# Two-layer trunk: forgetting attention, dilated attention, gated per-layer embeddings, final norm

A Trainium2 kernel in Tile, and a series of changes to it. Each change is traced through the code, then its result is given.

The kernel runs 512 tokens of width 1,024 through a forgetting-attention layer and a dilated-attention layer, each followed by a gated addition of projected per-layer embeddings. Weights pass through `Stream`, which loads granules into three `wraw` slots and splits each into a rounded high part and a remainder in five `whi`/`wlo` slots, so that three matmuls per product keep precision. `token_rows` and `feature_rows` accumulate in PSUM banks taken by tag, and evacuation closures run on ScalarE and VectorE while `side` and `chain` interleave transposes and attention steps. The up-projections go to the DRAM tiles `up_dram` and return in `load_up`; from the output of the first attention on, tokens are kept in residue order, column 128r + i holding token 4i + r. Data dependencies, slot releases and semaphores are generated from the traced accesses of each tile.

## The inputs

The reference program's inputs, by name, type and shape:

~~~text
x: float32 [1, 512, 1024]
p: float32 [2, 1, 512, 256]
fox_norm: float32 [1, 1024]
fox_w_in: float32 [1, 1024, 4112]
fox_b_f: float32 [1, 16]
fox_w_out: float32 [1, 1024, 1024]
dil_norm: float32 [1, 1024]
dil_w_in: float32 [1, 1024, 10240]
dil_w_out: float32 [1, 1024, 1024]
ple_w_up: float32 [2, 256, 1024]
ple_w_gate: float32 [2, 1024, 1024]
final_norm: float32 [1024]
~~~

## The kernel

This version passes the check below. Parts that the changes do not touch are left out, as marked.

~~~python
from collections import deque
from contextlib import ExitStack
import concourse.bass as bass
import concourse.tile as tile
from concourse import mybir
from concourse._compat import with_exitstack
F32 = mybir.dt.float32
F32R = mybir.dt.float32r
I32 = mybir.dt.int32
AF = mybir.ActivationFunctionType
OP = mybir.AluOpType
PS = bass.MemoryType.PSUM
P, T, D, KT, NB = 128, 512, 1024, 8, 4
C = 512
BIG = 1e30
EPS = 1e-6
def f32(ap):
    return ap.bitcast(F32)
@with_exitstack
def trunk_kernel(ctx, tc, x, p, fox_norm, fox_w_in, fox_b_f, fox_w_out, dil_norm, dil_w_in,
                 dil_w_out, ple_w_up, ple_w_gate, final_norm, out):
    nc = tc.nc
    PE, ACT, DVE, POOL, SP = nc.tensor, nc.scalar, nc.vector, nc.gpsimd, nc.sync
    base = ctx.enter_context(tc.tile_pool(name="base", bufs=1))
    ps = ctx.enter_context(tc.tile_pool(name="ps", bufs=1, space=PS))
    dram = ctx.enter_context(tc.tile_pool(name="dram", bufs=1, space=bass.MemoryType.DRAM))
    uid = [0]
    def nm(s):
        uid[0] += 1
        return f"{s}_{uid[0]}"
    def bank(i):
        return ps.tile([P, 512], F32, tag=f"bank{i}", bufs=1, name=nm("ps"))
    class Stream:
        RAW, SPLIT, AHEAD, EARLY = 3, 5, 3, 1
        def __init__(self):
            self.items, self.raw, self.parts = [], {}, {}
            self.nd = self.ns = self.nu = 0
        def add(self, w, k0, nk, c0, cw, pad=0):
            self.items.append((w, k0, nk, c0, cw, pad))
            return len(self.items) - 1
        def _load(self, i):
            w, k0, nk, c0, cw, pad = self.items[i]
            t = base.tile([P, nk, pad or cw], F32, tag="wraw", bufs=self.RAW, name=nm("wraw"))
            if pad:
                POOL.memset(t, 0.0)
            src = w[k0 * P:(k0 + nk) * P, c0:c0 + cw].rearrange("(k p) c -> p k c", p=P)
            if i == 0:
                for k in range(nk):
                    self.before[k]()
                    SP.dma_start(t[:, k, :], src[:, k, :])
            else:
                SP.dma_start(t[:, :, :cw], src)
            self.raw[i] = t
        def _split(self, i):
            self._part(i, slice(None))
            self.raw.pop(i)
        def _part(self, i, k):
            t = self.raw[i]
            if i not in self.parts:
                self.parts[i] = tuple(base.tile(list(t.shape), F32R, tag=n, bufs=self.SPLIT, name=nm(n))
                                      for n in ("whi", "wlo"))
            hi, lo = self.parts[i]
            ACT.activation(hi[:, k], t[:, k], AF.Copy)
            DVE.tensor_tensor(lo[:, k], t[:, k], f32(hi)[:, k], OP.subtract)
        def first(self, k):
            self._part(0, slice(k, k + 1))
            if k == 1:
                self.raw.pop(0)
                self.ns = 1
        def pair(self, ia, ib, pool):
# ... lines 71 to 76 left out
            def split(src, n):
                hi = base.tile([P, KT, P], F32R, tag="whi", bufs=self.SPLIT, name=nm("whi"))
                lo = base.tile([P, KT, P], F32R, tag="wlo", bufs=self.SPLIT, name=nm("wlo"))
                ACT.activation(hi[:, :n], src, AF.Copy)
                DVE.tensor_tensor(lo[:, :n], src, f32(hi[:, :n]), OP.subtract)
                return [(hi[:, i:i + 4], lo[:, i:i + 4]) for i in range(0, n, 4)]
            a11, a12 = split(ra, KT)
            s1, s2 = (pool.tile([P, KT, P], F32, tag=f"ws{i}", bufs=1, name=nm("ws")) for i in range(2))
# ... lines 85 to 92 left out
        def quad(self, i0, pool):
# ... lines 94 to 98 left out
            def split(src):
                hi = base.tile([P, 4, 256], F32R, tag="whi", bufs=self.SPLIT, name=nm("whi"))
                lo = base.tile([P, 4, 256], F32R, tag="wlo", bufs=self.SPLIT, name=nm("wlo"))
                ACT.activation(hi, src, AF.Copy)
                DVE.tensor_tensor(lo, src, f32(hi), OP.subtract)
                return hi, lo
            def temp(i):
                return pool.tile([P, 4, 256], F32, tag=f"ws{i}", bufs=1, name=nm("ws"))
# ... lines 107 to 118 left out
            yield split(a22)
            self.prefetch(i0 + 6)
            DVE.tensor_tensor(s2, a12, s2, OP.subtract)
            self.prefetch(i0 + 7)
            yield split(s2)
        def prefetch(self, n):
            while self.nd < min(n, len(self.items)):
                self._load(self.nd)
                self.nd += 1
        def get(self, i):
            assert i == self.nu, (i, self.nu)
            self.nu += 1
            e = i + 1 + self.EARLY
            while self.ns < min(e, len(self.items)) and self.ns not in paired:
                self.prefetch(self.ns + 1)
                self._split(self.ns)
                self.ns += 1
            self.prefetch(i + 1 + self.AHEAD)
            return self.parts.pop(i)
    ws = Stream()
    paired = set()
    fw, dw = fox_w_in[0], dil_w_in[0]
    def tok_granules(w, c0, nk=KT):
        return [ws.add(w, k, 2, c0, 512) for k in range(0, nk, 2)]
    def feat_granule(w, c0):
        return ws.add(w, 0, KT, c0, P)
    g_up0 = [ws.add(ple_w_up[0], 0, 2, c * 512, 512) for c in range(2)]
    g_v = [tok_granules(fw, 2048)]
    g_f = ws.add(fw, 0, KT, 4096, 16, pad=P)
    g_v.append(tok_granules(fw, 2560))
    g_q, g_k, g_z = [], [], []
    for i in range(8):
        g_q.append(feat_granule(fw, i * P))
        g_k.append(feat_granule(fw, 1024 + i * P))
        g_z.append(feat_granule(fw, 3072 + i * P))
    g_fo = [tok_granules(fox_w_out[0], c * 512) for c in range(2)]
    g_g0 = [tok_granules(ple_w_gate[0], c * 512) for c in range(2)]
    g_up1 = [ws.add(ple_w_up[1], 0, 2, c * 512, 512) for c in range(2)]
    QUADS = ((0, 2), (1, 1), (1, 2))
    g_dv, g_dq, g_dk, g_dz = {}, {}, {}, {}
# ... lines 159 to 179 left out
        def __init__(self):
            self.q, self.t, self.gens = deque(), 0, deque()
        def push(self, fn, lag=0):
            self.q.append((self.t + lag, fn))
        def tick(self, n=1.0):
            self.t += 1
            while self.q and self.q[0][0] <= self.t:
                self.q.popleft()[1]()
        def flush(self):
            while self.q:
                self.q.popleft()[1]()
    side = Side()
    chain = deque()
    def step(n=1):
        for _ in range(n):
            while chain:
                try:
                    next(chain[0])
                    break
                except StopIteration:
                    chain.popleft()
    def drive(main, steps=1, at={}):
        for i, _ in enumerate(main):
            side.tick()
            step(steps if isinstance(steps, int) else steps[i])
            if i in at:
                at[i]()
    def finish():
        while chain:
            step()
    tok = [0, 1, 2, 3]
    def token_rows(act, granules, lhs, evac, group=1, nk=KT, halves=False):
        tiles = [None] * NB
        assert not halves or group >= len(granules)
        ng = len(granules)
        for g0 in range(0, ng, group):
            parts = {}
            for b in range(NB):
                if tiles[b] is None:
                    tiles[b] = bank(tok[b])
                end = g0 + group >= ng
                cols = ((0, 256), (256, 512)) if halves and b == NB - 1 and end else ((0, 512),)
                for c0, c1 in cols:
                    for gi in range(g0, min(g0 + group, ng)):
                        if gi not in parts:
                            parts[gi] = ws.get(granules[gi])
                        wh, wl = parts[gi]
                        if gi == 0 and c0 > 0:
                            tiles[b] = rotate(tr)
                        o = tiles[b][:, c0:c1]
                        for kk in range(2):
                            k = 2 * gi + kk
                            xh, xl = lhs(act[0], k, b), lhs(act[1], k, b)
                            first, last = k == 0, k == nk - 1
                            PE.matmul(o, xh, wh[:, kk, c0:c1], start=first, stop=False)
                            PE.matmul(o, xh, wl[:, kk, c0:c1], start=False, stop=False)
                            PE.matmul(o, xl, wh[:, kk, c0:c1], start=False, stop=last)
                        if gi == ng - 1:
                            if len(cols) > 1:
                                evac(b, o, c0, c1)
                            else:
                                evac(b, o)
                        yield
    def blk(a, k, b):
        return a[:, k, b * P:(b + 1) * P]
    def rows(t):
        return t.rearrange("(i r) d -> r i d", r=4)
    mm, tr = [0, 1], [4, 5]
    def rotate(banks):
        banks.append(banks.pop(0))
        return bank(banks[-1])
    def feature_rows(act, granule, evac):
        wh, wl = ws.get(granule)
        t = rotate(mm)
        for k in range(KT):
            xh, xl = act[0][:, k, :], act[1][:, k, :]
            PE.matmul(t, wh[:, k, :], xh, start=(k == 0), stop=False)
            PE.matmul(t, wh[:, k, :], xl, start=False, stop=False)
            PE.matmul(t, wl[:, k, :], xh, start=False, stop=(k == KT - 1))
            if k % 2 == 1:
                if k == KT - 1:
                    evac(t)
                yield
    def pair_rows(xb, ia, ib, pool, dst_a, dst_b):
        a11, a12, a22, s1, s2, s3, s4 = ws.pair(ia, ib, pool)
        b1, b2, b3, b4 = (rotate(mm)[:, :256] for _ in range(4))
        p1, u2, u4 = (pool.tile([P, 256], F32, tag=f"sum{i}", bufs=1, name=nm("sum")) for i in range(3))
        def product(o, a, b, first, last):
            for k in range(4):
                ah, al, bh, bl = a[0][:, k, :], a[1][:, k, :], b[0][:, k, :], b[1][:, k, :]
                PE.matmul(o, ah, bh, start=(first and k == 0), stop=False, skip_group_check=not first)
                PE.matmul(o, ah, bl, start=False, stop=False, skip_group_check=not first)
                PE.matmul(o, al, bh, start=False, stop=(last and k == 3), skip_group_check=not first)
        def add(dst, bank_, other):
            d, v = dst
            last["sum"] = DVE.tensor_tensor(d, v(bank_), v(other), OP.add)
# ... lines 276 to 297 left out
        yield
    def quad_rows(xb, i0, pool, temps, v):
        combos = ws.quad(i0, pool)
        ready = deque()
        b1, b2, b3, b4 = (rotate(mm) for _ in range(4))
        p1, u2, u4 = temps
        def dst(cols, h):
            return v[:, 2 * h:2 * h + 2, 256 * cols:256 * cols + 256]
        def halves(t):
            return t.rearrange("p (r c) -> p r c", r=2)
        def product(o, n, first):
            while len(ready) < 5:
                c = next(combos, None)
                if c is None:
                    break
                ready.append(c)
            wh, wl = ready.popleft()
            for r in range(2):
                oo = o[:, r * 256:(r + 1) * 256]
                for k in range(4):
                    xh, xl = (a[:, k, r * P:(r + 1) * P] for a in xb[n])
                    PE.matmul(oo, xh, wh[:, k, :], start=first and r == 0 and k == 0, stop=False,
                              skip_group_check=True)
                    PE.matmul(oo, xh, wl[:, k, :], start=False, stop=False, skip_group_check=True)
                    PE.matmul(oo, xl, wh[:, k, :], start=False, stop=(k == 3), skip_group_check=True)
        product(b1, "11", True)
        ACT.activation(p1, b1, AF.Copy)
        yield
        product(b2, "t2", True)
        DVE.tensor_tensor(u2, b2, p1, OP.add)
        yield
        product(b4, "t1", True)
        DVE.tensor_tensor(u4, b4, u2, OP.add)
        yield
        product(b3, "t3", True)
        DVE.tensor_tensor(dst(1, 1), halves(b3), halves(u4), OP.add)
        yield
        product(b1, "21", False)
        ACT.activation(dst(0, 0), halves(b1), AF.Copy)
        yield
        product(b3, "t4", False)
        DVE.tensor_tensor(dst(1, 0), halves(b3), halves(u2), OP.add)
        yield
        product(b4, "22", False)
        DVE.tensor_tensor(dst(0, 1), halves(b4), halves(u2), OP.add)
        yield
    last = {}
    def split_out(hi, lo, src):
        last["act"] = ACT.activation(hi, src, AF.Copy)
        DVE.tensor_tensor(lo, src, f32(hi), OP.subtract)
    ident = base.tile([P, P], F32, name="ident")
    def consts():
        POOL.memset(ident, 0.0)
        POOL.affine_select(out=ident, in_=ident, compare_op=OP.not_equal, fill=1.0, base=0,
                           pattern=[[-1, P]], channel_multiplier=1)
    def act_pair(name):
        hi = base.tile([P, KT, T], F32R, tag="acthi", bufs=2, name=nm(name))
        lo = base.tile([P, KT, T], F32R, tag="actlo", bufs=2, name=nm(name))
        return hi, lo
    def transpose_to(act, k0, b, src):
        t = rotate(tr)
        for i in range(4):
            PE.transpose(t[:, i * P:(i + 1) * P], src[:, i * P:(i + 1) * P], ident)
        tv = t.rearrange("p (k n) -> p k n", k=4)
        split_out(act[0][:, k0:k0 + 4, b * P:(b + 1) * P],
                  act[1][:, k0:k0 + 4, b * P:(b + 1) * P], tv)
    def load_gain(g, pool, name):
        t = pool.tile([P, D], F32, tag="gain", bufs=1, name=nm(name))
        SP.dma_start(t, bass.AP(tensor=g.tensor, offset=g.offset, ap=[[0, P], [1, D]]))
        return t
    def rstd_of(pool, ss):
        w = pool.tile([P, 5], F32, tag="rstd", bufs=4, name=nm("rstd"))
# ... lines 370 to 380 left out
    def square_sum(pool, src, acc):
        j = pool.tile([P, 512], F32, tag="junk", bufs=1, name=nm("junk"))
        ACT.activation(j[:, :src.shape[1]], src, AF.Square, scale=D ** -0.5, accum_out=acc)
    fox = ExitStack()
    vp = fox.enter_context(tc.tile_pool(name="foxv", bufs=1))
    xnT = act_pair("xnT")
    up_dram = [[dram.tile([P, D], F32, name=f"up{l}_dram{b}") for b in range(NB)] for l in range(2)]
    h_dram = [dram.tile([P, D], F32, name=f"h_dram{b}") for b in range(NB)]
    def load_p(L, pool):
        pin = pool.tile([P, NB, 256], F32, tag="pin", bufs=1, name=nm("pin"))
        SP.dma_start(pin, p[L, 0].rearrange("(p b) c -> p b c", p=P))
        return pin
    def p_columns(pool, pin, then=lambda k: None):
        pT = [pool.tile([P, 2, T], F32R, tag=f"pT{i}", bufs=1, name=nm("pT")) for i in range(2)]
        for k in range(2):
            t = rotate(tr)
            for b in range(NB):
                PE.transpose(t[:, b * P:(b + 1) * P], pin[:, b, k * P:(k + 1) * P], ident)
            split_out(pT[0][:, k, :], pT[1][:, k, :], t)
            then(k)
        return pT
    def up_rows(L, pool, pT, granules):
        for c in range(2):
            def evac(b, t):
                u = pool.tile([P, 512], F32, tag="upo", bufs=3, name=nm("upo"))
                ACT.activation(u, t, AF.Copy, scale=0.5)
                SP.dma_start(up_dram[L][b][:, c * 512:(c + 1) * 512], u)
            yield from token_rows(pT, [granules[c]], blk, evac, nk=2)
    with tc.tile_pool(name="start", bufs=1) as sp:
        consts()
        pin = sp.tile([P, NB, 256], F32, tag="pin", bufs=1, name=nm("pin"))
        def load_p0(k):
            SP.dma_start(pin[:, :, k * P:(k + 1) * P],
                         p[0, 0, :, k * P:(k + 1) * P].rearrange("(p b) c -> p b c", p=P))
        ws.before = [lambda: load_p0(0), lambda: load_p0(1)]
        ws.prefetch(1)
        x_in = base.tile([P, NB, D], F32, tag="qkh", bufs=1, name="x_in")
        xs = [x_in[:, b, :] for b in range(NB)]
        def load_x(b):
            SP.dma_start(xs[b], x[0, b * P:(b + 1) * P, :])
        load_x(0)
        ws.prefetch(2)
        load_x(1)
        gain = load_gain(fox_norm, sp, "gain")
        load_x(2)
        load_x(3)
        ACT.preload_act_table_set("natural_log_exp_and_others")
        def start_block(b):
            ss = sp.tile([P, 2], F32, tag="ss", bufs=2, name=nm("ss"))
            for c in range(2):
                square_sum(sp, xs[b][:, c * 512:(c + 1) * 512], ss[:, c:c + 1])
            rstd = rstd_of(sp, ss)
            xn = sp.tile([P, D], F32, tag="xn", bufs=2, name=nm("xn"))
            DVE.scalar_tensor_tensor(xn, xs[b], rstd, gain, OP.mult, OP.mult)
            for c in range(2):
                side.push(lambda c=c: transpose_to(xnT, 4 * c, b, xn[:, c * 512:(c + 1) * 512]), 1)
        vs = vp.tile([P, NB, 16, 2, 64], F32R, name="vs")
        def v_evac(c):
            def f(b, t):
                hs = slice(8 * c, 8 * c + 8)
                split_out(vs[:, b, hs, 0, :], vs[:, b, hs, 1, :], t.rearrange("p (h d) -> p h d", d=64))
            return f
        pT0 = p_columns(sp, pin, ws.first)
        with tc.issue_after(last["act"].ins):
            for n, _ in enumerate(up_rows(0, sp, pT0, g_up0)):
                side.tick()
                if n in (4, 7):
                    start_block((n - 4) // 3)
            side.flush()
        for n, _ in enumerate(token_rows(xnT, g_v[0], blk, v_evac(0), group=4)):
            side.tick()
            if n in (1, 4):
                start_block(2 + (n - 1) // 3)
    fp = fox.enter_context(tc.tile_pool(name="fox", bufs=1))
    wide = fp.tile([P, 512], F32, name="wide")
    DVE.memset(wide, 0.0)
    POOL.affine_select(out=wide[:, 384:512], in_=wide[:, 384:512], compare_op=OP.is_ge, fill=BIG,
                       base=0, pattern=[[-1, P]], channel_multiplier=1)
    qk = base.tile([P, 8, T], F32R, tag="qkh", bufs=1, name="qk")
    q1, q2, k1, k2 = ([qk[:, 2 * n + s, :] for s in range(2)] for n in range(4))
# ... lines 461 to 465 left out
    PTN = 1408
    pth, ptl = (fp.tile([P, PTN], F32R, name=n) for n in ("pth", "ptl"))
    DVE.memset(f32(pth)[:, 896:1024], 0.0)
    DVE.memset(f32(ptl)[:, 896:1024], 0.0)
    bf = fp.tile([16, 1], F32, name="bf")
    ACT.dma_start(bf, fox_b_f.rearrange("o h -> h o"))
    cc = fp.tile([P, T], F32R, name="cc")
    def f_evac(t):
        with tc.tile_pool(name="gate", bufs=1) as gp:
            u, e, w, l = (gp.tile([16, T], F32, name=nm("f")) for _ in range(4))
            ACT.activation(u, t[:16], AF.Identity, bias=bf)
            DVE.tensor_tensor(u, t[32:48], u, OP.add)
            DVE.scalar_tensor_tensor(e, u, -1.0, u, OP.mult, OP.max)
            ACT.activation(e, e, AF.Exp, scale=-1.0)
            DVE.tensor_scalar(w, e, 1.0, None, OP.add)
            ACT.activation(l, w, AF.Ln)
            DVE.scalar_tensor_tensor(e, w, 1.0, e, OP.subtract, OP.subtract)
            ACT.activation(w, l, AF.Exp, scale=-1.0)
            DVE.tensor_tensor(e, e, w, OP.mult)
            DVE.tensor_tensor(l, l, e, OP.subtract)
            DVE.scalar_tensor_tensor(l, u, 0.0, l, OP.min, OP.subtract)
            DVE.tensor_tensor_scan(u, l, l, 0.0, OP.add, OP.bypass)
            ACT.activation(cc[:16], u, AF.Copy)
            DVE.tensor_tensor(cc[64:80], u, f32(cc[:16]), OP.subtract)
            ACT.preload_act_table_set("exp_and_others")
    def f_rows():
        wh, wl = ws.get(g_f)
        DVE.tensor_copy(wh[:, :, 32:48], f32(wl)[:, :, :16])
        t = rotate(mm)
        for k in range(KT):
            PE.matmul(t, wh[:, k, :], xnT[0][:, k, :], start=(k == 0), stop=False)
            PE.matmul(t, wh[:, k, :], xnT[1][:, k, :], start=False, stop=(k == KT - 1))
            if k % 2:
                if k == KT - 1:
                    f_evac(t)
                yield
    drive(f_rows())
    drive(token_rows(xnT, g_v[1], blk, v_evac(1)))
    def q_evac(t):
        for s in range(2):
            a, o = 64 * s, 64 * (1 - s)
            ACT.activation(q1[s][a:a + 64], t[a:a + 64], AF.Copy, scale=-0.125)
            DVE.scalar_tensor_tensor(q1[s][o:o + 64], t[a:a + 64], -0.125, f32(q1[s])[a:a + 64],
                                     OP.mult, OP.subtract)
            ACT.activation(q2[s][a:a + 64], t[a:a + 64], AF.Copy, scale=-0.125)
    def c_rows(i):
        for s in range(2):
            o = 64 * (1 - s)
            POOL.dma_start(k2[s][o:o + 2], cc.rearrange("(s p) n -> s p n", s=2)[:, 2 * i + s, :])
    def k_evac(t):
        for s in range(2):
            a, o = 64 * s, 64 * (1 - s)
            ACT.activation(k1[s][a:a + 64], t[a:a + 64], AF.Copy)
            DVE.tensor_tensor(k2[s][a:a + 64], t[a:a + 64], f32(k1[s])[a:a + 64], OP.subtract)
            ACT.activation(k1[s][o:o + 64], t[a:a + 64], AF.Copy)
    def silu2_evac(dst):
        def f(t):
            ACT.activation(dst, t, AF.Tanh, scale=0.5)
            DVE.scalar_tensor_tensor(dst, dst, 1.0, t, OP.add, OP.mult)
        return f
    ozT = act_pair("ozT")
    def fox_scores(st):
        st["p"] = []
        late = deque()
        def normalize(w, b, pr):
            DVE.reciprocal(w[:, 8 + b:9 + b], w[:, 4 + b:5 + b])
            DVE.tensor_scalar(pr, pr, w[:, 8 + b:9 + b], None, OP.mult)
        for s in range(2):
            pt = fp.tile([P, 1280], F32, tag="prob", bufs=2, name=nm("prob"))
            w = fp.tile([P, 12], F32, tag="fstat", bufs=4, name=nm("fstat"))
# ... lines 536 to 557 left out
    PTO = (0, 512, 1152, 896)
    held = deque()
    def fox_values(i, st, sz):
        oz = fp.tile([P, T], F32, tag="oz", bufs=1, name=nm("oz"))
        ozr = fp.tile([P, T], F32, tag="ozr", bufs=1, name=nm("ozr"))
        def turn(s, grp, o):
            t = rotate(tr)
            n = 0
            for kb in grp:
                for qb in range(kb, NB):
                    c = qb * (qb + 1) // 2 * P + kb * P
                    PE.transpose(t[:, n:n + P], st["p"][s][:, c:c + P], ident)
                    n += P
            return lambda: split_out(pth[:, o:o + n], ptl[:, o:o + n], t[:, :n])
        def value(s):
            ot = bank(6 + s)
            for kb in range(NB):
                q0 = min(kb, 2) * P
                n = T - q0
                o = PTO[kb]
                v = vs[:, kb, 2 * i + s].rearrange("p a d -> p (a d)")
                PE.matmul(ot[:, q0:], v, pth[:, o:o + n], start=(kb == 0), stop=False)
                PE.matmul(ot[:, q0:], v, ptl[:, o:o + n], start=False, stop=(kb == NB - 1))
            low = fp.tile([64, T], F32, tag="olow", bufs=1, name=nm("olow"))
            ACT.activation(low, ot[64:128], AF.Copy)
            DVE.tensor_tensor(oz[64 * s:64 * s + 64], ot[:64], low, OP.add)
            if s == 1:
                DVE.scalar_tensor_tensor(ozr.rearrange("p (r i) -> p i r", r=4),
                                         oz.rearrange("p (i r) -> p i r", r=4), 0.5,
                                         sz.rearrange("p (i r) -> p i r", r=4), OP.mult, OP.mult)
                split_out(ozT[0][:, i, :], ozT[1][:, i, :], ozr)
        groups = ((0,), 0), ((1,), 512), ((3, 2), 1024)
        for _ in range(0):
            yield
        for grp, o in groups:
            turn(0, grp, o)()
            yield
# ... lines 595 to 601 left out
        for _ in range(1):
            yield
        held.append(lambda: value(1))
    def release():
        while held:
            held.popleft()()
    def last_value():
        release()
        yield
    c_rows(0)
    for i in range(8):
# ... lines 613 to 617 left out
        sz = fp.tile([P, T], F32, tag="sz", bufs=2, name=nm("sz"))
# ... lines 619 to 621 left out
    HT = 6
    def mid_layer(L, act, g_out, g_gate, resid, prev, g_next, done, halves=False, ready=None):
        env = {}
        def open_h():
            h = env["h"] = base.tile([P, NB, D], F32, tag="qkh", bufs=1, name=nm("h"))
            for b in range(NB):
                POOL.dma_start(h[:, b, :], resid(b))
        def open_mid():
            finish()
            prev.close()
            mp = env["pool"] = mid.enter_context(tc.tile_pool(name=f"mid{L}", bufs=1))
            env["up"] = mp.tile([P, NB, D], F32, name=nm("up"))
            env["hT"] = act_pair("hT")
            env["ss"] = mp.tile([P, NB, 3], F32, name=nm("ss"))
        def load_up():
            env["gain"] = load_gain(g_next, env["pool"], "gain")
            for b in range(NB):
                POOL.dma_start(env["up"][:, b, :], up_dram[L][b])
        def out_evac(c):
            def f(b, t):
                if "pool" not in env:
                    open_mid()
                h = env["h"][:, b, c * 512:(c + 1) * 512]
                DVE.tensor_tensor(h, t, h, OP.add)
                side.push(lambda: transpose_to(env["hT"], 4 * c, b, h), 2)
            return f
        drive(token_rows(act, g_out[0], blk, out_evac(0)), [1] * 11 + [100] + [1] * 4,
              at={HT: open_h, 11: ready or (lambda: None)})
        drive(token_rows(act, g_out[1], blk, out_evac(1)), at={3: load_up})
        mp, h, up, hT, ss = (env[n] for n in ("pool", "h", "up", "hT", "ss"))
        def gate_evac(c):
            def f(b, t, c0=0, c1=512):
                s = slice(c * 512 + c0, c * 512 + c1)
                th = mp.tile([P, 512], F32, tag="th", bufs=3, name=nm("th"))[:, :c1 - c0]
                ACT.activation(th, t, AF.Tanh, scale=0.5)
                DVE.scalar_tensor_tensor(th, th, 1.0, up[:, b, s], OP.add, OP.mult)
                DVE.tensor_tensor(h[:, b, s], h[:, b, s], th, OP.add)
                n = c + (c0 > 0)
                square_sum(mp, h[:, b, s], ss[:, b, n:n + 1])
                if halves and c == 0:
                    DVE.tensor_tensor(up[:, b, s], h[:, b, s], env["gain"][:, s], OP.mult)
                if s.stop == D:
                    done(b, mp, h, ss[:, b, :n + 1], env["gain"], up[:, b, :])
                elif halves and c == 1:
                    DVE.tensor_tensor(up[:, b, s], h[:, b, s], env["gain"][:, s], OP.mult)
            return f
        pin = load_p(1, mp) if L == 0 else None
        drive(token_rows(hT, g_gate[0], blk, gate_evac(0)))
        if L == 0:
            env["pT"] = p_columns(mp, pin)
        drive(token_rows(hT, g_gate[1], blk, gate_evac(1), group=4, halves=halves))
        return mp, env.get("pT")
    xn2T = []
    def to_dil(b, mp, h, ss, gain, hg):
        if b == 0:
            xn2T.append(act_pair("xn2T"))
        SP.dma_start(h_dram[b], h[:, b, :])
        rstd = rstd_of(mp, ss)
        xn = mp.tile([P, D], F32, tag="xn", bufs=2, name=nm("xn"))
        DVE.scalar_tensor_tensor(xn, h[:, b, :], rstd, gain, OP.mult, OP.mult)
        for c in range(2):
            side.push(lambda c=c: transpose_to(xn2T[0], 4 * c, b, xn[:, c * 512:(c + 1) * 512]), 10)
    mid = ExitStack()
    mp, pT1 = mid_layer(0, ozT, g_fo, g_g0, lambda b: rows(x[0])[b], fox, dil_norm, to_dil)
    drive(up_rows(1, mp, pT1, g_up1))
    side.flush()
    mid.close()
    dil = ExitStack()
    dp = dil.enter_context(tc.tile_pool(name="dil", bufs=1))
    xT = xn2T[0]
    d0, d1, d2 = (dp.tile([P, n], F32, name=f"dist{i}") for i, n in enumerate((256, P, P)))
    for r in range(4):
        d = d0[32 * r:32 * r + 32]
        cols = [[-P, 2], [-1, 4], [-4, 32]]
        POOL.iota(d, pattern=cols, base=P + r, channel_multiplier=4, allow_small_or_imprecise_dtypes=True)
        POOL.affine_select(out=d, in_=d, compare_op=OP.is_ge, fill=BIG, base=P + r, pattern=cols,
                           channel_multiplier=4)
        POOL.affine_select(out=d, in_=d, compare_op=OP.is_ge, fill=BIG, base=-r,
                           pattern=[[P, 2], [1, 4], [4, 32]], channel_multiplier=-4)
    POOL.iota(d1, pattern=[[-4, P]], base=0, channel_multiplier=4, allow_small_or_imprecise_dtypes=True)
    POOL.affine_select(out=d1, in_=d1, compare_op=OP.is_ge, fill=BIG, base=0, pattern=[[-1, P]],
                       channel_multiplier=1)
    POOL.memset(d2, BIG)
    for n in range(32):
        POOL.affine_select(out=d2, in_=d2, compare_op=OP.not_equal, fill=16.0 * n, base=-4 * n,
                           pattern=[[-1, P]], channel_multiplier=1)
    qk = base.tile([P, 8, T], F32, tag="qkh", bufs=1, name="qk2")
    slope = lambda g, j: 2.0 ** (-8.0 * (g * 8 + j + 1) / 24)
    scale = 128 ** -0.5
    xb = {f"{i + 1}{h + 1}": [a[:, 4 * i:4 * i + 4, 256 * h:256 * h + 256] for a in xT]
# ... lines 712 to 715 left out
    def by_block(d):
        return lambda h: (d.rearrange("p (b r i) -> p r b i", b=4, r=4)[:, 2 * h:2 * h + 2],
                          lambda t: t.rearrange("p (r b i) -> p r b i", r=2, b=4))
    def by_residue(d):
        return lambda h: (d[:, 256 * h:256 * h + 256], lambda t: t)
    def combine_x():
        xf = dp.tile([P, 4, 4, 256], F32, tag="ozf", bufs=1, name="xf")
        b11, b12, b21, b22 = (xf[:, i] for i in range(4))
        for n, d in (("11", b11), ("12", b12), ("22", b22), ("21", b21)):
            DVE.tensor_tensor(d, f32(xb[n][0]), f32(xb[n][1]), OP.add)
        DVE.tensor_tensor(b11, b12, b11, OP.subtract)
        DVE.tensor_tensor(b12, b22, b12, OP.subtract)
        DVE.tensor_tensor(b22, b22, b11, OP.subtract)
        DVE.tensor_tensor(b21, b21, b22, OP.subtract)
        for n, d in (("t1", b11), ("t2", b22), ("t3", b12), ("t4", b21)):
            split_out(xb[n][0], xb[n][1], d)
    def dil_scores(j, st):
        bias0 = dp.tile([P, 256], F32, tag="bias0", bufs=1, name=nm("bias0"))
        bias1 = dp.tile([P, 256], F32, tag="bias1", bufs=1, name=nm("bias1"))
# ... lines 735 to 737 left out
        p0 = dp.tile([P, NB, 256], F32, tag="p0", bufs=1, name=nm("p0"))
        p1 = dp.tile([P, NB, 256], F32, tag="p1", bufs=1, name=nm("p1"))
        own = dp.tile([P, 8, 2], F32, tag="own", bufs=2, name=nm("own"))
        oth = dp.tile([P, 8, 2], F32, tag="oth", bufs=2, name=nm("oth"))
        st.update(p0=p0, p1=p1, own=own, oth=oth)
        q, k = st["q"], st["k"]
        for h in range(2):
# ... lines 745 to 750 left out
            for b in (2 * h, 2 * h + 1):
                c0 = P if b == 0 else 0
                o = (b % 2) * 256
                DVE.tensor_tensor_reduce(out=p0[:, b, c0:], in0=t[:, o + c0:o + 256], in1=bias0[:, c0:],
                                         scale=-scale, scalar=3e38, op0=OP.add, op1=OP.min,
                                         accum_out=own[:, b, 0:1])
                ACT.activation(p0[:, b, c0:], p0[:, b, c0:], AF.Exp, scale=-1.0,
                               bias=own[:, b, 0:1], accum_out=own[:, b, 1:2])
            yield
        for h in range(2):
            t = bank((3, 5 if j == 7 else 6)[h])
            for r in (2 * h, 2 * h + 1):
                for g in (1, 2):
                    o = (r % 2) * 256 + (g - 1) * P
                    PE.matmul(t[:, o:o + P], q[g][:, r, :], k[g][:, r, :], start=True, stop=True)
            for r in (2 * h, 2 * h + 1):
                o = (r % 2) * 256
                DVE.tensor_tensor_reduce(out=p1[:, r, :], in0=t[:, o:o + 256], in1=bias1,
                                         scale=-scale, scalar=3e38, op0=OP.add, op1=OP.min,
                                         accum_out=own[:, 4 + r, 0:1])
                ACT.activation(p1[:, r, :], p1[:, r, :], AF.Exp, scale=-1.0,
                               bias=own[:, 4 + r, 0:1], accum_out=own[:, 4 + r, 1:2])
            yield
        da = dram.tile([P, 4, 2], F32, tag="sta", bufs=2, name=nm("sta"))
        db = dram.tile([P, 4, 2], F32, tag="stb", bufs=2, name=nm("stb"))
        for d, c in ((da, 0), (db, 4)):
            for n in range(4):
                SP.dma_start(d.rearrange("(m i) n s -> i m n s", m=4)[:, :, n, :],
                             own[32 * n:32 * n + 32, c:c + 4, :])
        SP.dma_start(oth[:, 4:8, :], da)
        SP.dma_start(oth[:, 0:4, :], db)
    LAG = 4
    def dil_values(j, st):
        for _ in range(6):
            yield
        own, oth, p0, p1, v = st["own"], st["oth"], st["p0"], st["p1"], st["v"]
        jc = (j % 4) * P
        w = dp.tile([P, 4, 8], F32, tag="alpha", bufs=2, name=nm("alpha"))
        DVE.tensor_tensor(w[:, 2, :], own[:, :, 0], oth[:, :, 0], OP.min)
        DVE.tensor_tensor(w[:, 0, :], w[:, 2, :], own[:, :, 0], OP.subtract)
        DVE.tensor_tensor(w[:, 1, :], w[:, 2, :], oth[:, :, 0], OP.subtract)
        ACT.activation(w[:, 0:2, :], w[:, 0:2, :], AF.Exp)
        DVE.tensor_tensor(w[:, 2, :], w[:, 0, :], own[:, :, 1], OP.mult)
        DVE.tensor_tensor(w[:, 3, :], w[:, 1, :], oth[:, :, 1], OP.mult)
        DVE.tensor_tensor(w[:, 2, :], w[:, 2, :], w[:, 3, :], OP.add)
        DVE.reciprocal(w[:, 3, :], w[:, 2, :])
        DVE.tensor_tensor(w[:, 0, :], w[:, 0, :], w[:, 3, :], OP.mult)
        for b in range(NB):
            c0 = P if b == 0 else 0
            DVE.tensor_scalar(p0[:, b, c0:], p0[:, b, c0:], w[:, 0, b:b + 1], None, OP.mult)
            ACT.activation(p1[:, b, :], p1[:, b, :], AF.Copy, scale=w[:, 0, 4 + b:5 + b])
            if b % 1 == 1 - 1 and b < NB - 1:
                yield
        for _ in range(1 if j < 7 else 4):
            yield
        pt0 = dp.tile([P, 7, P], F32, tag="pt0", bufs=1, name=nm("pt0"))
        pt1 = dp.tile([P, 8, P], F32, tag="pt1", bufs=1, name=nm("pt1"))
        for pp, pt, lo in ((p0, pt0, 1), (p1, pt1, 0)):
            for h in range(2):
                t = rotate(tr)
                first = lo if h == 0 else 0
                for n in range(first, 4):
                    m = 4 * h + n
                    PE.transpose(t[:, n * P:(n + 1) * P], pp[:, m // 2, (m % 2) * P:(m % 2 + 1) * P], ident)
                src = t[:, first * P:].rearrange("p (n q) -> p n q", q=P)
                if h == 0 or pp is p1:
                    ACT.activation(pt[:, 4 * h + first - lo:4 * h + 4 - lo, :], src, AF.Copy)
                else:
                    DVE.tensor_copy(pt[:, 4 * h + first - lo:4 * h + 4 - lo, :], src)
                yield
        o0, o1 = bank(6), bank(7)
        for b in range(NB):
            cs = slice(b * P, (b + 1) * P)
            if b > 0:
                PE.matmul(o0[:, cs], v[0][:, b - 1, jc:jc + P], pt0[:, 2 * b - 1, :], start=True, stop=False)
            PE.matmul(o0[:, cs], v[0][:, b, jc:jc + P], pt0[:, 2 * b, :], start=(b == 0), stop=True)
        yield
        for r in range(NB):
            cs = slice(r * P, (r + 1) * P)
            for g in (1, 2):
                PE.matmul(o1[:, cs], v[g][:, r, jc:jc + P], pt1[:, 2 * r + g - 1, :],
                          start=(g == 1), stop=(g == 2))
        while j not in gates:
            yield
        sz = gates[j]
        u = ozf[:, j, :]
        ACT.activation(u, o1, AF.Copy)
        by_r = u.rearrange("p (r b i) -> p r b i", r=4, b=4)
        DVE.tensor_tensor(by_r, o0.rearrange("p (b r i) -> p r b i", r=4, b=4), by_r, OP.add)
        DVE.scalar_tensor_tensor(u, u, 0.5, sz, OP.mult, OP.mult)
        yield
    def gate_rows(ja, jb):
        z = [dp.tile([P, T], F32, tag="sz", bufs=2, name=nm("sz")) for _ in range(2)]
        yield from pair_rows(xb, g_dz[ja], g_dz[jb], dp, *(by_residue(d) for d in z))
        def silu(j, d):
            th = ozf[:, j, :]
            ACT.activation(th, d, AF.Tanh, scale=0.5)
            with tc.issue_after(last["sum"].ins):
                DVE.scalar_tensor_tensor(d, th, 1.0, d, OP.add, OP.mult)
            gates[j] = d
        late = jb < 6
        side.push(lambda: silu(ja, z[0]), 4 * late)
        side.push(lambda: silu(jb, z[1]), 7 * late)
        if not late:
            side.flush()
    def to_blocks(v):
        d = dram.tile([NB, P, 512], F32, tag="vd", bufs=2, name=nm("vd"))
        for r in range(NB):
            POOL.dma_start(d[r], v[:, r, :])
        for r in range(NB):
            POOL.dma_start(v[32 * r:32 * r + 32], d[r].rearrange("(b i) c -> i b c", b=4))
    gates = {}
    mm[:], tr[:], tok[:] = [0, 1, 2, 4], [5, 3], [0, 1, 2, 4]
    for hf in range(2):
        v = [dp.tile([P, NB, 512], F32, tag=f"v{g}", bufs=1, name=nm("v"))
             for g in range(3)]
        for g in range(3):
            def dv_evac(b, t, g=g, v=v):
                if b % 2:
                    ACT.activation(v[g][:, b, :], t, AF.Copy)
                else:
                    DVE.tensor_copy(v[g][:, b, :], t)
            if hf == 0 and g == QUADS[0][1]:
                combine_x()
                ozf = dp.tile([P, 8, T], F32, tag="ozf", bufs=1, name="ozf")
# ... lines 876 to 900 left out
    def to_out(b, mp, h, ss, gain, hg):
        rstd = rstd_of(mp, ss)
        o = mp.tile([P, D], F32, tag="o", bufs=2, name=nm("o"))
# ... lines 904 to 916 left out
    def split_oz(ks):
        for k in ks:
            split_out(ozT2[0][:, k, :], ozT2[1][:, k, :], ozf[:, k, :])
# ... lines 920 to 925 left out
_INS = ['x', 'p', 'fox_norm', 'fox_w_in', 'fox_b_f', 'fox_w_out', 'dil_norm', 'dil_w_in', 'dil_w_out',
        'ple_w_up', 'ple_w_gate', 'final_norm']
_OUTS = [((1, 512, 1024), 'float32')]
def kernel(**inputs):
# ... lines 930 to 936 left out
    for name in _INS:
        a = _np.ascontiguousarray(inputs[name])
        arrays[f"in_{name}_dram"] = a
        args.append(nc.dram_tensor(f"in_{name}_dram", a.shape, _mybir.dt.from_np(a.dtype), kind="ExternalInput").ap())
    for i, (shape, dtype) in enumerate(_OUTS):
        dt = _mybir.dt.from_np(_np.dtype(dtype))
        args.append(nc.dram_tensor(f"out_{i}_dram", shape, dt, kind="ExternalOutput").ap())
# ... lines 944 to 949 left out
~~~

## The check

Each version is built for the chip and then run in the instruction-level simulator with its race detector on. The run must end, and the outputs must be finite and agree with the reference within bounds. A version can fail by a data race (a PSUM bank conflict among them), a semaphore race, a deadlock, NaN or inf, wrong values, a read of memory that it has not written, or a refusal by the build. The simulator fills memory that was never written with NaN and refuses most reads of bytes that still belong to an earlier tile. Tile gives a tile its slot at its first write; tiles of one tag take their slots in the order in which the code first writes them, while other ready work may be reordered; a deadlock over slots is found when the kernel is built.

## Change 1, to the kernel above

~~~diff
--- before.py
+++ after.py
@@ -46,8 +46,7 @@
             src = w[k0 * P:(k0 + nk) * P, c0:c0 + cw].rearrange("(k p) c -> p k c", p=P)
             if i == 0:
                 for k in range(nk):
-                    self.before[k]()
-                    SP.dma_start(t[:, k, :], src[:, k, :])
+                    ACT.dma_start(t[:, k, :], src[:, k, :])
             else:
                 SP.dma_start(t[:, :, :cw], src)
             self.raw[i] = t
@@ -402,26 +401,30 @@
     def up_rows(L, pool, pT, granules):
         for c in range(2):
             def evac(b, t):
-                u = pool.tile([P, 512], F32, tag="upo", bufs=3, name=nm("upo"))
+                u = pool.tile([P, 512], F32, tag="upo", bufs=(8, 3)[L], name=nm("upo"))
                 ACT.activation(u, t, AF.Copy, scale=0.5)
-                SP.dma_start(up_dram[L][b][:, c * 512:(c + 1) * 512], u)
+                store = lambda: SP.dma_start(up_dram[L][b][:, c * 512:(c + 1) * 512], u)
+                if L == 0:
+                    stores.append(store)
+                else:
+                    store()
             yield from token_rows(pT, [granules[c]], blk, evac, nk=2)
+    stores = []
     with tc.tile_pool(name="start", bufs=1) as sp:
         consts()
-        pin = sp.tile([P, NB, 256], F32, tag="pin", bufs=1, name=nm("pin"))
-        def load_p0(k):
-            SP.dma_start(pin[:, :, k * P:(k + 1) * P],
-                         p[0, 0, :, k * P:(k + 1) * P].rearrange("(p b) c -> p b c", p=P))
-        ws.before = [lambda: load_p0(0), lambda: load_p0(1)]
+        pin = load_p(0, sp)
         ws.prefetch(1)
+        idle = bank(7)
+        for n in range(18):
+            PE.transpose(idle[:, n % 4 * P:(n % 4 + 1) * P], ident, ident)
+        ws.prefetch(2)
         x_in = base.tile([P, NB, D], F32, tag="qkh", bufs=1, name="x_in")
         xs = [x_in[:, b, :] for b in range(NB)]
         def load_x(b):
             SP.dma_start(xs[b], x[0, b * P:(b + 1) * P, :])
         load_x(0)
-        ws.prefetch(2)
+        gain = load_gain(fox_norm, sp, "gain")
         load_x(1)
-        gain = load_gain(fox_norm, sp, "gain")
         load_x(2)
         load_x(3)
         ACT.preload_act_table_set("natural_log_exp_and_others")
@@ -451,6 +454,9 @@
             side.tick()
             if n in (1, 4):
                 start_block(2 + (n - 1) // 3)
+            if n > 7:
+                with tc.issue_after(last["act"].ins):
+                    stores.pop(0)()
     fp = fox.enter_context(tc.tile_pool(name="fox", bufs=1))
     wide = fp.tile([P, 512], F32, name="wide")
     DVE.memset(wide, 0.0)
~~~

The change moves granule 0's load to the ACT queue, adds idle transposes, and holds layer 0's up-projection stores in `stores` until the first `g_v` pass. Two things are to be checked: whether all eight stores are issued while their `upo` tiles still hold their slots, and whether each held `store` writes the column half of `up_dram[0]` that its own `u` was computed for.

`evac` runs eight times for layer 0, and `bufs=(8, 3)[L]` gives `upo` eight slots, so each `u` keeps its own. The `g_v[0]` loop lies inside the `start` pool's block, and with `group=4` it yields 4 blocks × 4 granules = 16 times. `if n > 7:` therefore pops at n = 8 to 15, eight times, before the pool closes. All eight stores are issued from live tiles.

In `store = lambda: SP.dma_start(up_dram[L][b][:, c * 512:(c + 1) * 512], u)`, `b` and `u` belong to one call of `evac`, but `c` belongs to the generator `up_rows` and is looked up when the lambda runs. The loop over `up_rows` has ended before the first pop, leaving `c` at 1.

All eight calls address columns 512:1024. Four put the first half's results there, and four write the second half over them. Columns 0:512 of every `up_dram[0]` tile stay unwritten, and `load_up`, which copies whole tiles beginning with b = 0, reads NaN in that half.

Verdict: it produces NaN or inf.

Result: the version produced NaN or inf.

~~~text
NonfiniteError: up0_dram0_69 has 65536 nan elements, 50%
~~~

## Change 2, to the kernel above

~~~diff
--- before.py
+++ after.py
@@ -46,10 +46,11 @@
             src = w[k0 * P:(k0 + nk) * P, c0:c0 + cw].rearrange("(k p) c -> p k c", p=P)
             if i == 0:
                 for k in range(nk):
-                    self.before[k]()
-                    SP.dma_start(t[:, k, :], src[:, k, :])
+                    ACT.dma_start(t[:, k, :], src[:, k, :])
             else:
-                SP.dma_start(t[:, :, :cw], src)
+                load = SP.dma_start(t[:, :, :cw], src)
+                if i == g_v[0][3]:
+                    last["load"] = load
             self.raw[i] = t
         def _split(self, i):
             self._part(i, slice(None))
@@ -135,6 +136,7 @@
                 self.ns += 1
             self.prefetch(i + 1 + self.AHEAD)
             return self.parts.pop(i)
+    last = {}
     ws = Stream()
     paired = set()
     fw, dw = fox_w_in[0], dil_w_in[0]
@@ -341,7 +343,6 @@
         product(b4, "22", False)
         DVE.tensor_tensor(dst(0, 1), halves(b4), halves(u2), OP.add)
         yield
-    last = {}
     def split_out(hi, lo, src):
         last["act"] = ACT.activation(hi, src, AF.Copy)
         DVE.tensor_tensor(lo, src, f32(hi), OP.subtract)
@@ -396,35 +397,43 @@
             t = rotate(tr)
             for b in range(NB):
                 PE.transpose(t[:, b * P:(b + 1) * P], pin[:, b, k * P:(k + 1) * P], ident)
+            if k == 0:
+                then(0)
             split_out(pT[0][:, k, :], pT[1][:, k, :], t)
-            then(k)
+            if k == 0:
+                with tc.issue_after(last["act"].ins):
+                    then(1)
         return pT
     def up_rows(L, pool, pT, granules):
         for c in range(2):
             def evac(b, t):
-                u = pool.tile([P, 512], F32, tag="upo", bufs=3, name=nm("upo"))
+                u = pool.tile([P, 512], F32, tag="upo", bufs=(8, 3)[L], name=nm("upo"))
                 ACT.activation(u, t, AF.Copy, scale=0.5)
-                SP.dma_start(up_dram[L][b][:, c * 512:(c + 1) * 512], u)
+                store = lambda c=c: SP.dma_start(up_dram[L][b][:, c * 512:(c + 1) * 512], u)
+                if L == 0:
+                    stores.append(store)
+                else:
+                    store()
             yield from token_rows(pT, [granules[c]], blk, evac, nk=2)
+    stores = []
     with tc.tile_pool(name="start", bufs=1) as sp:
         consts()
-        pin = sp.tile([P, NB, 256], F32, tag="pin", bufs=1, name=nm("pin"))
-        def load_p0(k):
-            SP.dma_start(pin[:, :, k * P:(k + 1) * P],
-                         p[0, 0, :, k * P:(k + 1) * P].rearrange("(p b) c -> p b c", p=P))
-        ws.before = [lambda: load_p0(0), lambda: load_p0(1)]
+        pin = load_p(0, sp)
         ws.prefetch(1)
+        ACT.preload_act_table_set("natural_log_exp_and_others")
+        idle = bank(7)
+        for n in range(16):
+            PE.transpose(idle[:, n % 4 * P:(n % 4 + 1) * P], ident, ident)
+        ws.prefetch(2)
         x_in = base.tile([P, NB, D], F32, tag="qkh", bufs=1, name="x_in")
         xs = [x_in[:, b, :] for b in range(NB)]
         def load_x(b):
             SP.dma_start(xs[b], x[0, b * P:(b + 1) * P, :])
         load_x(0)
-        ws.prefetch(2)
+        gain = load_gain(fox_norm, sp, "gain")
         load_x(1)
-        gain = load_gain(fox_norm, sp, "gain")
         load_x(2)
         load_x(3)
-        ACT.preload_act_table_set("natural_log_exp_and_others")
         def start_block(b):
             ss = sp.tile([P, 2], F32, tag="ss", bufs=2, name=nm("ss"))
             for c in range(2):
@@ -451,6 +460,9 @@
             side.tick()
             if n in (1, 4):
                 start_block(2 + (n - 1) // 3)
+            if n > 7:
+                with tc.issue_after(last["load"].ins):
+                    stores.pop(0)()
     fp = fox.enter_context(tc.tile_pool(name="fox", bufs=1))
     wide = fp.tile([P, 512], F32, name="wide")
     DVE.memset(wide, 0.0)
@@ -485,9 +497,10 @@
             DVE.tensor_tensor(l, l, e, OP.subtract)
             DVE.scalar_tensor_tensor(l, u, 0.0, l, OP.min, OP.subtract)
             DVE.tensor_tensor_scan(u, l, l, 0.0, OP.add, OP.bypass)
-            ACT.activation(cc[:16], u, AF.Copy)
+            done = ACT.activation(cc[:16], u, AF.Copy)
             DVE.tensor_tensor(cc[64:80], u, f32(cc[:16]), OP.subtract)
-            ACT.preload_act_table_set("exp_and_others")
+            with tc.issue_after(done.ins):
+                ACT.preload_act_table_set("exp_and_others")
     def f_rows():
         wh, wl = ws.get(g_f)
         DVE.tensor_copy(wh[:, :, 32:48], f32(wl)[:, :, :16])
~~~

The change moves granule 0's load to the ACT queue, adds idle transposes, reorders early loads and preloads, and issues layer 0's held stores behind a recorded weight load. Two things are to be checked: whether `last["load"]` is set and can issue without waiting on any store queued behind it, and whether the eight closures in `stores` fill all of `up_dram[0]` before `load_up` reads it.

`g_up0` holds granules 0 and 1 and `g_v[0]` granules 2 to 5, so `g_v[0][3]` is 5. `get(0)` prefetches through granule 3 and `get(1)` through 4. `get(2)`, at n = 0 of the `g_v[0]` loop, calls `prefetch(6)`, which loads granule 5 and sets `last["load"]`; stores are traced from n = 8. That load is the sixth `wraw` tile on three slots, so it waits for granule 2's split, which writes the third of five `whi` slots. Eight `upo` slots serve eight `u` tiles, so no evacuation on ScalarE waits for a store. The edge from each store back to the load closes no circle.

`up_rows` appends 2 halves × 4 blocks = 8 closures. `lambda c=c` fixes the half, while `b` and `u` are local to each `evac` call. The loop yields 16 times, and n = 8 to 15 pops all eight. Each writes 128 × 512 elements, together filling four tiles of 1,024 columns. `load_up` is traced later on the same DRAM tiles, so its reads are made to wait for these writes.

Verdict: it passes the check.

Result: the version passed the check.

## Change 3, on top of change 2

~~~diff
--- before.py
+++ after.py
@@ -48,9 +48,7 @@
                 for k in range(nk):
                     ACT.dma_start(t[:, k, :], src[:, k, :])
             else:
-                load = SP.dma_start(t[:, :, :cw], src)
-                if i == g_v[0][3]:
-                    last["load"] = load
+                SP.dma_start(t[:, :, :cw], src)
             self.raw[i] = t
         def _split(self, i):
             self._part(i, slice(None))
@@ -136,7 +134,6 @@
                 self.ns += 1
             self.prefetch(i + 1 + self.AHEAD)
             return self.parts.pop(i)
-    last = {}
     ws = Stream()
     paired = set()
     fw, dw = fox_w_in[0], dil_w_in[0]
@@ -343,6 +340,7 @@
         product(b4, "22", False)
         DVE.tensor_tensor(dst(0, 1), halves(b4), halves(u2), OP.add)
         yield
+    last = {}
     def split_out(hi, lo, src):
         last["act"] = ACT.activation(hi, src, AF.Copy)
         DVE.tensor_tensor(lo, src, f32(hi), OP.subtract)
@@ -397,12 +395,8 @@
             t = rotate(tr)
             for b in range(NB):
                 PE.transpose(t[:, b * P:(b + 1) * P], pin[:, b, k * P:(k + 1) * P], ident)
-            if k == 0:
-                then(0)
             split_out(pT[0][:, k, :], pT[1][:, k, :], t)
-            if k == 0:
-                with tc.issue_after(last["act"].ins):
-                    then(1)
+            then(k)
         return pT
     def up_rows(L, pool, pT, granules):
         for c in range(2):
@@ -420,9 +414,8 @@
         consts()
         pin = load_p(0, sp)
         ws.prefetch(1)
-        ACT.preload_act_table_set("natural_log_exp_and_others")
         idle = bank(7)
-        for n in range(16):
+        for n in range(18):
             PE.transpose(idle[:, n % 4 * P:(n % 4 + 1) * P], ident, ident)
         ws.prefetch(2)
         x_in = base.tile([P, NB, D], F32, tag="qkh", bufs=1, name="x_in")
@@ -434,6 +427,7 @@
         load_x(1)
         load_x(2)
         load_x(3)
+        ACT.preload_act_table_set("natural_log_exp_and_others")
         def start_block(b):
             ss = sp.tile([P, 2], F32, tag="ss", bufs=2, name=nm("ss"))
             for c in range(2):
@@ -461,7 +455,7 @@
             if n in (1, 4):
                 start_block(2 + (n - 1) // 3)
             if n > 7:
-                with tc.issue_after(last["load"].ins):
+                with tc.issue_after(last["act"].ins):
                     stores.pop(0)()
     fp = fox.enter_context(tc.tile_pool(name="fox", bufs=1))
     wide = fp.tile([P, 512], F32, name="wide")
@@ -497,10 +491,9 @@
             DVE.tensor_tensor(l, l, e, OP.subtract)
             DVE.scalar_tensor_tensor(l, u, 0.0, l, OP.min, OP.subtract)
             DVE.tensor_tensor_scan(u, l, l, 0.0, OP.add, OP.bypass)
-            done = ACT.activation(cc[:16], u, AF.Copy)
+            ACT.activation(cc[:16], u, AF.Copy)
             DVE.tensor_tensor(cc[64:80], u, f32(cc[:16]), OP.subtract)
-            with tc.issue_after(done.ins):
-                ACT.preload_act_table_set("exp_and_others")
+            ACT.preload_act_table_set("exp_and_others")
     def f_rows():
         wh, wl = ws.get(g_f)
         DVE.tensor_copy(wh[:, :, 32:48], f32(wl)[:, :, :16])
@@ -784,14 +777,12 @@
                 ACT.activation(p1[:, r, :], p1[:, r, :], AF.Exp, scale=-1.0,
                                bias=own[:, 4 + r, 0:1], accum_out=own[:, 4 + r, 1:2])
             yield
-        da = dram.tile([P, 4, 2], F32, tag="sta", bufs=2, name=nm("sta"))
-        db = dram.tile([P, 4, 2], F32, tag="stb", bufs=2, name=nm("stb"))
-        for d, c in ((da, 0), (db, 4)):
-            for n in range(4):
-                SP.dma_start(d.rearrange("(m i) n s -> i m n s", m=4)[:, :, n, :],
-                             own[32 * n:32 * n + 32, c:c + 4, :])
-        SP.dma_start(oth[:, 4:8, :], da)
-        SP.dma_start(oth[:, 0:4, :], db)
+        da = dram.tile([T, 2], F32, tag="sta", bufs=2, name=nm("sta"))
+        db = dram.tile([T, 2], F32, tag="stb", bufs=2, name=nm("stb"))
+        SP.dma_start(da.rearrange("(b p) s -> p b s", p=P), own[:, 0:4, :])
+        SP.dma_start(db.rearrange("(i r) s -> i r s", r=4), own[:, 4:8, :])
+        SP.dma_start(oth[:, 4:8, :], da.rearrange("(i r) s -> i r s", r=4))
+        SP.dma_start(oth[:, 0:4, :], db.rearrange("(b p) s -> p b s", p=P))
     LAG = 4
     def dil_values(j, st):
         for _ in range(6):
@@ -847,9 +838,8 @@
             yield
         sz = gates[j]
         u = ozf[:, j, :]
-        ACT.activation(u, o1, AF.Copy)
-        by_r = u.rearrange("p (r b i) -> p r b i", r=4, b=4)
-        DVE.tensor_tensor(by_r, o0.rearrange("p (b r i) -> p r b i", r=4, b=4), by_r, OP.add)
+        ACT.activation(u.rearrange("p (i r) -> p r i", r=4), o1.rearrange("p (r i) -> p r i", r=4), AF.Copy)
+        DVE.tensor_tensor(u, o0, u, OP.add)
         DVE.scalar_tensor_tensor(u, u, 0.5, sz, OP.mult, OP.mult)
         yield
     def gate_rows(ja, jb):
~~~

The change reverts some early scheduling, exchanges softmax statistics through `[T, 2]` DRAM tiles, and rewrites how `dil_values` combines `o0` and `o1`. Two things are to be checked: whether the partition order of `own` is the token order that the `da` and `db` views assume in filling `oth`, and whether `o0`, the reordered `o1`, `sz` and the readers of `ozf` share one column order.

`rows(x[0])[b]` and `ozr` leave `xn2T` with token 4i + r at column 128r + i. `by_block` moves column (r, b, i) to (b, r, i), so partition 32r + i of `own[:, b, :]` is token 128b + 4i + r, as `d0` also has it. The view `da.rearrange("(b p) s -> p b s", p=P)` puts partition p at row 128b + p. Row 1 thus receives partition 1, token 4, and `oth[:, 4:8, :]` reads row 1 for token 1. `db` is filled in token order, but its reader puts token 1 on partition 1 of block 0, where `own` holds token 4. `w` merges statistics of different tokens.

Column 32 of `o0` is (b, r, i) = (0, 1, 0), token 1. The new activation puts token 32 of `o1` at column 32 of `u`. `sz`, in `by_residue` order, holds token 128 there. This second fault mixes three tokens, after `w` has already misscaled `p0` and `p1`. Every element is written, and the output is finite and wrong.

Verdict: it gives wrong values.

Result: the version gave wrong values.

~~~text
output 0 (1, 512, 1024): relative error 1.042e+00 (under 2e-2 is asked for); farthest at (0, 361, 189): -4.541528701782227 for 9.803912162780762
~~~

## Change 4, on top of change 2

~~~diff
--- before.py
+++ after.py
@@ -48,9 +48,7 @@
                 for k in range(nk):
                     ACT.dma_start(t[:, k, :], src[:, k, :])
             else:
-                load = SP.dma_start(t[:, :, :cw], src)
-                if i == g_v[0][3]:
-                    last["load"] = load
+                SP.dma_start(t[:, :, :cw], src)
             self.raw[i] = t
         def _split(self, i):
             self._part(i, slice(None))
@@ -136,7 +134,6 @@
                 self.ns += 1
             self.prefetch(i + 1 + self.AHEAD)
             return self.parts.pop(i)
-    last = {}
     ws = Stream()
     paired = set()
     fw, dw = fox_w_in[0], dil_w_in[0]
@@ -343,6 +340,7 @@
         product(b4, "22", False)
         DVE.tensor_tensor(dst(0, 1), halves(b4), halves(u2), OP.add)
         yield
+    last = {}
     def split_out(hi, lo, src):
         last["act"] = ACT.activation(hi, src, AF.Copy)
         DVE.tensor_tensor(lo, src, f32(hi), OP.subtract)
@@ -397,12 +395,8 @@
             t = rotate(tr)
             for b in range(NB):
                 PE.transpose(t[:, b * P:(b + 1) * P], pin[:, b, k * P:(k + 1) * P], ident)
-            if k == 0:
-                then(0)
             split_out(pT[0][:, k, :], pT[1][:, k, :], t)
-            if k == 0:
-                with tc.issue_after(last["act"].ins):
-                    then(1)
+            then(k)
         return pT
     def up_rows(L, pool, pT, granules):
         for c in range(2):
@@ -420,9 +414,8 @@
         consts()
         pin = load_p(0, sp)
         ws.prefetch(1)
-        ACT.preload_act_table_set("natural_log_exp_and_others")
         idle = bank(7)
-        for n in range(16):
+        for n in range(18):
             PE.transpose(idle[:, n % 4 * P:(n % 4 + 1) * P], ident, ident)
         ws.prefetch(2)
         x_in = base.tile([P, NB, D], F32, tag="qkh", bufs=1, name="x_in")
@@ -434,6 +427,7 @@
         load_x(1)
         load_x(2)
         load_x(3)
+        ACT.preload_act_table_set("natural_log_exp_and_others")
         def start_block(b):
             ss = sp.tile([P, 2], F32, tag="ss", bufs=2, name=nm("ss"))
             for c in range(2):
@@ -461,7 +455,7 @@
             if n in (1, 4):
                 start_block(2 + (n - 1) // 3)
             if n > 7:
-                with tc.issue_after(last["load"].ins):
+                with tc.issue_after(last["act"].ins):
                     stores.pop(0)()
     fp = fox.enter_context(tc.tile_pool(name="fox", bufs=1))
     wide = fp.tile([P, 512], F32, name="wide")
@@ -497,10 +491,9 @@
             DVE.tensor_tensor(l, l, e, OP.subtract)
             DVE.scalar_tensor_tensor(l, u, 0.0, l, OP.min, OP.subtract)
             DVE.tensor_tensor_scan(u, l, l, 0.0, OP.add, OP.bypass)
-            done = ACT.activation(cc[:16], u, AF.Copy)
+            ACT.activation(cc[:16], u, AF.Copy)
             DVE.tensor_tensor(cc[64:80], u, f32(cc[:16]), OP.subtract)
-            with tc.issue_after(done.ins):
-                ACT.preload_act_table_set("exp_and_others")
+            ACT.preload_act_table_set("exp_and_others")
     def f_rows():
         wh, wl = ws.get(g_f)
         DVE.tensor_copy(wh[:, :, 32:48], f32(wl)[:, :, :16])
@@ -595,10 +588,8 @@
             ACT.activation(low, ot[64:128], AF.Copy)
             DVE.tensor_tensor(oz[64 * s:64 * s + 64], ot[:64], low, OP.add)
             if s == 1:
-                DVE.scalar_tensor_tensor(ozr.rearrange("p (r i) -> p i r", r=4),
-                                         oz.rearrange("p (i r) -> p i r", r=4), 0.5,
-                                         sz.rearrange("p (i r) -> p i r", r=4), OP.mult, OP.mult)
-                split_out(ozT[0][:, i, :], ozT[1][:, i, :], ozr)
+                DVE.scalar_tensor_tensor(oz, oz, 0.5, sz, OP.mult, OP.mult)
+                split_out(ozT[0][:, i, :], ozT[1][:, i, :], oz)
         groups = ((0,), 0), ((1,), 512), ((3, 2), 1024)
         for _ in range(0):
             yield
@@ -695,7 +686,7 @@
         for c in range(2):
             side.push(lambda c=c: transpose_to(xn2T[0], 4 * c, b, xn[:, c * 512:(c + 1) * 512]), 10)
     mid = ExitStack()
-    mp, pT1 = mid_layer(0, ozT, g_fo, g_g0, lambda b: rows(x[0])[b], fox, dil_norm, to_dil)
+    mp, pT1 = mid_layer(0, ozT, g_fo, g_g0, lambda b: x[0, b * P:(b + 1) * P, :], fox, dil_norm, to_dil)
     drive(up_rows(1, mp, pT1, g_up1))
     side.flush()
     mid.close()
@@ -703,14 +694,11 @@
     dp = dil.enter_context(tc.tile_pool(name="dil", bufs=1))
     xT = xn2T[0]
     d0, d1, d2 = (dp.tile([P, n], F32, name=f"dist{i}") for i, n in enumerate((256, P, P)))
-    for r in range(4):
-        d = d0[32 * r:32 * r + 32]
-        cols = [[-P, 2], [-1, 4], [-4, 32]]
-        POOL.iota(d, pattern=cols, base=P + r, channel_multiplier=4, allow_small_or_imprecise_dtypes=True)
-        POOL.affine_select(out=d, in_=d, compare_op=OP.is_ge, fill=BIG, base=P + r, pattern=cols,
-                           channel_multiplier=4)
-        POOL.affine_select(out=d, in_=d, compare_op=OP.is_ge, fill=BIG, base=-r,
-                           pattern=[[P, 2], [1, 4], [4, 32]], channel_multiplier=-4)
+    POOL.iota(d0, pattern=[[-1, 256]], base=P, channel_multiplier=1, allow_small_or_imprecise_dtypes=True)
+    POOL.affine_select(out=d0, in_=d0, compare_op=OP.is_ge, fill=BIG, base=P, pattern=[[-1, 256]],
+                       channel_multiplier=1)
+    POOL.affine_select(out=d0, in_=d0, compare_op=OP.is_ge, fill=BIG, base=0, pattern=[[1, 256]],
+                       channel_multiplier=-1)
     POOL.iota(d1, pattern=[[-4, P]], base=0, channel_multiplier=4, allow_small_or_imprecise_dtypes=True)
     POOL.affine_select(out=d1, in_=d1, compare_op=OP.is_ge, fill=BIG, base=0, pattern=[[-1, P]],
                        channel_multiplier=1)
~~~

The change reverts some early scheduling and puts fox's output, the layer 0 residual and the `d0` distances into natural token order. Two things are to be checked: whether rows of `ozT`, `resid` and `up_dram[0]` meet in `mid_layer` in one token order, and whether `d0` matches the order in which `by_block`, `own` and `oth` index the tokens of `xn2T`.

`load_p` reads `p[L, 0].rearrange("(p b) c -> p b c", p=P)`, so row p of block b in `pin`, in `pT0` and then in `up_dram[0][b]` is token 4p + b. The diff leaves that line alone. `ozT` now takes `oz` unpermuted, and `resid` is `x[0, b * P:(b + 1) * P, :]`, so row p of `h[:, b, :]` is token 128b + p. `gate_evac` multiplies the gate of one by `up[:, b, s]` of the other. The two indices agree when 127b = 3p, which is 2 rows of 512. Row 1 of block 0 adds token 4's embedding to token 1, and `to_dil` carries the sum into `xn2T`.

`by_block` still moves column (r, b, i) to (b, r, i). `own` and `oth` permute back consistently, but with `xn2T` in natural order, partition 32r + i of block b is token 128r + 32b + i. The new `d0` gives partitions 31 and 32 of block 0 distance 1; they hold tokens 31 and 128. This second fault acts in layer 1, after layer 0's sums are already wrong. All values stay finite.

Verdict: it gives wrong values.

Result: the version gave wrong values.

~~~text
output 0 (1, 512, 1024): relative error 1.409e+00 (under 2e-2 is asked for); farthest at (0, 232, 1021): -8.7208890914917 for 9.728948593139648
~~~

## Change 5, on top of change 2

~~~diff
--- before.py
+++ after.py
@@ -48,9 +48,7 @@
                 for k in range(nk):
                     ACT.dma_start(t[:, k, :], src[:, k, :])
             else:
-                load = SP.dma_start(t[:, :, :cw], src)
-                if i == g_v[0][3]:
-                    last["load"] = load
+                SP.dma_start(t[:, :, :cw], src)
             self.raw[i] = t
         def _split(self, i):
             self._part(i, slice(None))
@@ -136,7 +134,6 @@
                 self.ns += 1
             self.prefetch(i + 1 + self.AHEAD)
             return self.parts.pop(i)
-    last = {}
     ws = Stream()
     paired = set()
     fw, dw = fox_w_in[0], dil_w_in[0]
@@ -343,6 +340,7 @@
         product(b4, "22", False)
         DVE.tensor_tensor(dst(0, 1), halves(b4), halves(u2), OP.add)
         yield
+    last = {}
     def split_out(hi, lo, src):
         last["act"] = ACT.activation(hi, src, AF.Copy)
         DVE.tensor_tensor(lo, src, f32(hi), OP.subtract)
@@ -397,12 +395,8 @@
             t = rotate(tr)
             for b in range(NB):
                 PE.transpose(t[:, b * P:(b + 1) * P], pin[:, b, k * P:(k + 1) * P], ident)
-            if k == 0:
-                then(0)
             split_out(pT[0][:, k, :], pT[1][:, k, :], t)
-            if k == 0:
-                with tc.issue_after(last["act"].ins):
-                    then(1)
+            then(k)
         return pT
     def up_rows(L, pool, pT, granules):
         for c in range(2):
@@ -420,9 +414,8 @@
         consts()
         pin = load_p(0, sp)
         ws.prefetch(1)
-        ACT.preload_act_table_set("natural_log_exp_and_others")
         idle = bank(7)
-        for n in range(16):
+        for n in range(18):
             PE.transpose(idle[:, n % 4 * P:(n % 4 + 1) * P], ident, ident)
         ws.prefetch(2)
         x_in = base.tile([P, NB, D], F32, tag="qkh", bufs=1, name="x_in")
@@ -434,6 +427,7 @@
         load_x(1)
         load_x(2)
         load_x(3)
+        ACT.preload_act_table_set("natural_log_exp_and_others")
         def start_block(b):
             ss = sp.tile([P, 2], F32, tag="ss", bufs=2, name=nm("ss"))
             for c in range(2):
@@ -461,7 +455,7 @@
             if n in (1, 4):
                 start_block(2 + (n - 1) // 3)
             if n > 7:
-                with tc.issue_after(last["load"].ins):
+                with tc.issue_after(last["act"].ins):
                     stores.pop(0)()
     fp = fox.enter_context(tc.tile_pool(name="fox", bufs=1))
     wide = fp.tile([P, 512], F32, name="wide")
@@ -497,10 +491,9 @@
             DVE.tensor_tensor(l, l, e, OP.subtract)
             DVE.scalar_tensor_tensor(l, u, 0.0, l, OP.min, OP.subtract)
             DVE.tensor_tensor_scan(u, l, l, 0.0, OP.add, OP.bypass)
-            done = ACT.activation(cc[:16], u, AF.Copy)
+            ACT.activation(cc[:16], u, AF.Copy)
             DVE.tensor_tensor(cc[64:80], u, f32(cc[:16]), OP.subtract)
-            with tc.issue_after(done.ins):
-                ACT.preload_act_table_set("exp_and_others")
+            ACT.preload_act_table_set("exp_and_others")
     def f_rows():
         wh, wl = ws.get(g_f)
         DVE.tensor_copy(wh[:, :, 32:48], f32(wl)[:, :, :16])
~~~

The change restores the earlier split order and table preloads, runs 18 idle transposes, and issues layer 0's held stores under `issue_after` on the latest split activation. Two things are to be checked: whether every store popped from `stores` reads its own `upo` tile and lands before `load_up` reads `up_dram[0]`, and whether the `idle` tile gives up bank 7 before `value` writes it.

Each `evac` call for layer 0 owns its `b` and `u`, and `lambda c=c` fixes the column half when the closure is made. Eight closures meet eight `upo` slots, so no evacuation waits for a store. The `g_v[0]` loop yields 4 × 4 = 16 times inside the `start` pool, and n = 8 to 15 pops all eight. `last["act"]` names a ScalarE instruction, while `issue_after` adds edges for instructions on that engine; the SP stores keep their data dependencies. The DRAM tiles are read by `load_up`, traced later in `mid_layer`, so the read waits for both halves.

`idle` is a tile of tag `bank7` with one slot. Its accessors are 18 PE transposes of `ident`, which `consts()` has filled, and its release waits for all of them. `value(1)` asks for `bank(7)` later, so its matmuls follow that release. Its first matmul, kb = 0, covers 512 columns with `start=True`; by the Trainium skill's page "PSUM — Partial Sum Buffer" this clears the bank's written-bits and overwrites. Nothing of the identity blocks enters the sum.

Verdict: it passes the check.

Result: the version passed the check.
